# A change to a kernel

A Trainium2 kernel in raw Bass. Each change is traced through the code before it is run; then its result is given, and at the end why.

## The inputs

From the reference program:

~~~python
D_MODEL = 1024
BATCH = 1
SEQ = 512
DEPTH = 1
MIX_WIDTH = D_MODEL
HEAD_DIM = 64
NSA_HEADS = 8
NSA_KV_GROUPS = 2
HEADS_PER_GROUP = NSA_HEADS // NSA_KV_GROUPS
NSA_WIDTH = NSA_HEADS * HEAD_DIM
KV_WIDTH = NSA_KV_GROUPS * HEAD_DIM
CONV_WIDTH = MIX_WIDTH - NSA_WIDTH
CONV_GROUPS = CONV_WIDTH // HEAD_DIM
CONV_K = 3
CMP_STRIDE = 16
CMP_BLOCK = 2 * CMP_STRIDE
CMP_HIDDEN = 128
SLC_BLOCK = 64
SLC_TOPK = 8
WINDOW = 256
Q_BLOCK = 64
FORCE_BONUS = 1.0e4
N_BUCKETS = 32
MAX_DISTANCE = 128
MEM_HEADS = 4
MEM_HEAD_DIM = 64
MEM_WIDTH = MEM_HEADS * MEM_HEAD_DIM
MEM_LEN = 256
FFN_HIDDEN = -(-8 * D_MODEL // (3 * 256)) * 256
RMS_EPS = 1e-6
NEG_INF = -1e30
IN_SIZES = (NSA_WIDTH,) + (KV_WIDTH,) * 6 + (3 * NSA_HEADS,) + (CONV_WIDTH,) * 3
IN_WIDTH = sum(IN_SIZES)
IN_SPLITS = tuple(int(s) for s in np.cumsum(IN_SIZES)[:-1])
CHUNK = 64
LEFT_CHUNKS = 8
A_HEADS = 8
A_HEAD_DIM = 64
A_WIDTH = A_HEADS * A_HEAD_DIM
REL_CLIP = 128
B_HEADS = 4
B_HEAD_DIM = 128
def setup_inputs(seed=0):
    out = dict(first_inputs(seed))
    for name, value in second_inputs(seed + 1).items():
        if name != "x":
            out[name + "_2"] = value
    return out
def setup_inputs(seed=0):
    import zlib
    import numpy as np
    out = dict(_drawn_inputs(seed))
    spreads = {}
    factors = {'b_ada_2': 6.157,
     'norm1_g_2': 8.0,
     'conv_w_2': 4.907,
     'conv_b_2': 64.0,
     'b_igate_2': 64.0,
     'b_fgate_2': 5.329,
     'rel_bias_2': 8.0,
     'mlstm_norm_g_2': 22.005,
     'norm2_g_2': 8.0,
     'final_g_2': 7.875}
    for name, (base, spread) in spreads.items():
        noise = np.random.default_rng([zlib.crc32(name.encode()), seed]).standard_normal(out[name].shape)
        drawn = base * np.exp(spread * noise) if base else spread * noise
        out[name] = __import__('jax').numpy.asarray(drawn.astype(out[name].dtype))
    for name, factor in factors.items():
        out[name] = (out[name] * factor).astype(out[name].dtype)
    return out
~~~

## The kernel

This version passes the check below. Parts that the changes do not touch are left out, as marked.

~~~python
from contextlib import ExitStack
import math
import numpy as np
import concourse.bass as bass
from concourse import mybir
F32 = mybir.dt.float32
F32R = mybir.dt.float32r
U32 = mybir.dt.uint32
ALU = mybir.AluOpType
ACT = mybir.ActivationFunctionType
AX = mybir.AxisListType
P = 128
T = 512
NT = T // P
D = 1024
KD = D // P
NH, HD = 8, 64
# ... lines 18 to 23 left out
RING = 4
# ... lines 25 to 28 left out
NE = 128
JB = 8
NB = NE // JB
TD = T - P
ND = NT - 1
NC = 112
GT = 16
# ... lines 36 to 42 stand in the diff
NEGATED = 8
GR = 7
GC = 6
WS = 4
AS = 4
PS = 4
LAST = 4
# ... lines 50 to 54 left out
    at = 0
# ... lines 56 to 64 left out
C_ID, C_ONE, C_IOTA, C_SEL, C_TRI, C_ROW = 0, 128, 256, 384, 896, 1024
N_CONST = 1025
# ... lines 67 to 166 left out
def build(nc, weights, x_in, mem_in, smalls_in, consts_in, sel_in, win_in, cmp_in, band_in, out):
    ctx = ExitStack()
    with ctx:
        def sb(name, shape, dt=F32):
            return ctx.enter_context(nc.sbuf_tensor(name, shape, dt))
        def sem(name):
            return ctx.enter_context(nc.semaphore(name))
# ... lines 174 to 176 left out
        ring = sb("ring", [P, RING, D])
# ... lines 178 to 181 left out
        const = sb("const", [P, N_CONST])
# ... lines 183 to 198 left out
        def at(first, *dims):
            n = int(np.prod(dims))
            assert first + n <= ARENA, (first, dims)
            v = arena[:, first:first + n]
            names = " ".join("abcd"[:len(dims)])
            return v if len(dims) == 1 else v.rearrange(
                f"p ({names}) -> p {names}", **{"abcd"[k]: dims[k] for k in range(len(dims))})
# ... lines 206 to 230 left out
        h_split = split("h_split", h_base, 0, 2, KD, T)
# ... lines 232 to 277 left out
        chosen = kept[:, :, 0:3 * P]
# ... lines 279 to 291 left out
        row_of = at(5760, 2, PICKS)
        gsum = at(6016, 2, NT, PH)
        chosenT = at(18432, 2, TD)
        row_at = at(19584, 2, PICKS).bitcast(U32)
        dots = at(19840, PICKS)
        gate0 = at(19968, PICKS)
        coef = at(20096, PICKS)
        gathered_rows = at(21056, GR, D)
        hot1 = at(0, HOT, P)
# ... lines 301 to 308 stand in the diff
        few_rows = at(15104, P)[P - XC:P]
        gblk = at(0, 2, TD // GT, JB * GT)
        act_in = at(8192, AS, TD)
        weighed = at(10240, 2, TD)
        p_split = split("weighted_split", arena_base, 11264, PS, 2, TD)
# ... lines 314 to 322 stand in the diff
        HEAD_BANK = (4, 5, 2, 3)
        gate_row = bank[5][:, P:P + TD]
        ident = const[:, C_ID:C_ID + P]
        ones = const[:, C_ONE:C_ONE + P]
        iota = const[:, C_IOTA:C_IOTA + P]
        rowmask = const[:, C_ROW:C_ROW + 1]
# ... lines 329 to 342 left out
        tile_loaded = [sem(f"tile_loaded{n}") for n in range(RING)]
# ... lines 344 to 431 left out
        score_out = sem("score_out")
        best_ready = sem("best_ready")
        best_exp = sem("best_exp")
        chosen_ready = sem("chosen_ready")
        chosen_turned = sem("chosen_turned")
        chosen_out = sem("chosen_out")
        rows_ready = sem("rows_of_picks_ready")
        x_rows = sem("x_rows_in_bank")
        few_spread = sem("x_of_few_tokens_by_group")
        few_moved = sem("rows_and_dots_of_few_tokens_moved")
        gathered = [sem(f"rows_gathered{n}") for n in range(GR)]
        gather_used = sem("gathered_rows_used")
        dots_gelu = sem("dots_gelu")
# ... lines 445 to 451 left out
        staged = sem("staged")
        stored = [sem("gates_stored0"), sem("gates_stored1")]
        g_loaded = [sem("gates_loaded0"), sem("gates_loaded1")]
        w_hi_ready = sem("w_hi_ready")
        w_lo_ready = sem("w_lo_ready")
        w_lo_odd = sem("w_lo_of_odd_late_tiles_ready")
# ... lines 458 to 526 left out
        def wait(eng, semaphore, value):
            if not isinstance(value, int) or value > 0:
                eng.wait_ge(semaphore, value)
# ... lines 530 to 534 left out
        block = ctx.enter_context(nc.Block())
        n_tiles = weights.shape[0]
        BEFORE = n_tiles - 3 * NE - 2
        assert BEFORE == len(KINDS)
        def freed(n):
            kind = KINDS[n]
            return {"S": w_ready, "R": raw_used, "A": ada_used}[kind], KINDS[:n + 1].count(kind)
# ... lines 542 to 568 stand in the diff
            return NE + e
# ... lines 570 to 578 stand in the diff
                sp.dma_start(ring[:, slot, :], weights[n]).then_inc(tile_loaded[slot], 16)
            def load_x(k):
                sp.dma_start(xT[:, k, :], x_in[k]).then_inc(x_loaded[k], 16)
            load_x(1)
            load(0, 0)
            load_x(3)
            load(1, 1)
            load_x(5)
            load_x(7)
            for n in range(2, BEFORE):
                if n >= RING:
                    sp.wait_ge(*freed(n - RING))
                if n == BEFORE - 16:
# ... lines 592 to 594 left out
                load(n, n % RING)
            def tile(e):
                sp.wait_ge(*(freed(BEFORE + e - RING) if e < RING else low_made(e - RING)))
                load(BEFORE + e, (BEFORE + e) % RING)
# ... lines 599 to 601 left out
            def act_back(e):
                wait(sp, weighed_ready, e - AS + 1)
                sp.dma_start(act_in[:, e % AS, 0:TU], acts_dram[e]).then_inc(act_loaded[e % AS], 16)
            def gates(b, c):
                wait(sp, weighed_ready, (b - 1) * JB)
# ... lines 607 to 610 left out
            for e in range(NE):
                if e == FIRST_SPREAD + BATCHES + 4:
                    for n in range(2):
                        sp.wait_ge(stored[n], 16 * (TD // GT // 2))
                    sp.wait_ge(hot_used, TD)
# ... lines 616 to 622 left out
                elif e == FEW_ROWS_AT + 1:
                    sp.wait_ge(few_moved, 16)
                    sp.dma_start(few_row_at, turned_dram[0]).then_inc(few_moved, 16)
                elif e == FEW_DOTS_AT:
                    sp.wait_ge(gather_used, CC)
                    sp.dma_start(turned_dram[1], few_dots).then_inc(few_moved, 16)
                elif e == FEW_DOTS_AT + 1:
                    sp.wait_ge(few_moved, 48)
                    sp.dma_start(few_gelu, by_token[1]).then_inc(few_moved, 16)
# ... lines 632 to 650 left out
        def _(pool):
# ... lines 652 to 658 left out
            def add_square(idx, k):
# ... lines 660 to 669 left out
                nc.gpsimd.tensor_tensor(sum_, before, sq[:, n % 2, :], ALU.add).then_inc(sq_summed, 1)
            half = [slice(g * HD, (g + 1) * HD) for g in range(2)]
            def attention_parts():
# ... lines 673 to 681 left out
                for g in range(2):
                    nc.gpsimd.tensor_tensor(k_low[half[g], :], qk[half[g], 6, :], k_twice[half[g], g, :],
                                            ALU.subtract).then_inc(k_lowered, 1)
# ... lines 685 to 694 left out
            def add_chunks(n, y):
                pool.wait_ge(y_scaled, len(BY_POOL) * (n + 1))
                pool.wait_ge(rstd_for_pool, n + 1)
                for i, k in enumerate(BY_POOL):
                    nc.gpsimd.tensor_tensor(y[:, k, :], y[:, k, :], rstd[:, :], ALU.mult).then_inc(y_multiplied, 1)
                    pool.wait_ge(y_multiplied, len(BY_POOL) * n + i + 1)
                    nc.gpsimd.tensor_tensor(xT[:, k, :], xT[:, k, :], y[:, k, :], ALU.add).then_inc(y_added, 1)
            count = 0
            for n, kind in enumerate(KINDS):
# ... lines 704 to 714 left out
                nc.gpsimd.tensor_tensor(w_split[:, (count - 1) % 2, 1, :], ring[:, n % RING, :],
                                        w_split[:, (count - 1) % 2, 0, :], ALU.subtract).then_inc(w_ready, 1)
# ... lines 717 to 724 left out
            def split_low(e):
                pool.wait_ge(w_hi_ready, e + 1)
                w = split_of(e)
                nc.gpsimd.tensor_tensor(w[:, 1, :], ring[:, (BEFORE + e) % RING, :], w[:, 0, :],
                                        ALU.subtract).then_inc(w_lo_ready, 1)
            expert_rows = weights.rearrange("n p d -> (n p) d")
            def gather(j):
                if j == 0:
                    pool.wait_ge(few_moved, 32)
                if j == CC:
                    pool.wait_ge(rows_ready, 2)
                wait(pool, gather_used, j - GR + 1)
                n = j - CC
                pick = row_at[:, n // PICKS, n % PICKS:n % PICKS + 1] if n >= 0 else few_row_at.bitcast(U32)[:, j:j + 1]
                nc.gpsimd.indirect_dma_start(gathered_rows[:, j % GR, :], None, expert_rows,
# ... lines 740 to 746 stand in the diff
                    issued += 1
            assert issued == UP_ROWS + PICKS
            for k in range(1, 4):
                add_square(10, k)
        @block.scalar
        def _(act_e):
            a = nc.scalar
            def link(ins, n=[0]):
                n[0] += 1
                ins.then_inc(act_chain, 1)
                act_e.wait_ge(act_chain, n[0])
            act_e.dma_start(small[:, :], smalls_in).then_inc(smalls_in_sem, 16)
            for k in range(0, KD, 2):
                act_e.dma_start(xT[:, k, :], x_in[k]).then_inc(x_loaded[k], 16)
                if k == 2:
                    act_e.dma_start(const[:, :], consts_in).then_inc(consts_in_sem, 16)
# ... lines 763 to 767 left out
            def root(idx, width, free=T):
                act_e.wait_ge(sq_summed, norm_base[idx + 1])
                wait(act_e, normed, plain_norms[idx])
                wait(act_e, low_ready, splits_before(idx))
# ... lines 772 to 796 left out
            def high(name, k, dst, free=T, shift=None):
# ... lines 798 to 802 left out
                a.activation(dst, whole(n)[:, 0:free], ACT.Copy).then_inc(high_ready, 1)
            def raw_high(idx, k, gain):
                a.activation(h_split[:, 0, k, :], xT[:, k, :], ACT.Copy, scale=gain(k)).then_inc(high_ready, 1)
# ... lines 806 to 815 left out
            def cast_upto(upto):
                while w_count[0] < min(upto, len(split_tiles)):
# ... lines 818 to 820 left out
                    act_e.wait_ge(tile_loaded[n % RING], 16 * (n // RING + 1))
# ... lines 822 to 825 left out
                    a.activation(w_split[:, s % 2, 0, :], ring[:, n % RING, :], ACT.Copy).then_inc(w_high, 1)
# ... lines 827 to 840 left out
            def softmax(u0, units, blocks, col, after=None, begun=0):
                for pair in range(units // 2 + 1):
                    for half in range(2):
# ... lines 844 to 847 left out
                        if i >= 0:
# ... lines 849 to 852 left out
                            a.activation(probT[:, u % 2, 0:w], bank[2 + u % 2][:, 0:w],
                                         ACT.Copy).then_inc(probT_ready, 1)
# ... lines 855 to 876 left out
            for kv in range(2):
                act_e.wait_ge(cmp_hidden, kv + 1)
                hidden_ = bank[6 - kv][:, 0:3 * NCMP].rearrange("p (g n) -> p g n", g=3)
                a.activation(pe_sum[:, kv:kv + 1], hidden_[:, 2, 0:1], ACT.Copy).then_inc(cmp_pe_sum, 1)
# ... lines 881 to 889 left out
            for g in range(2):
                rows_ = slice(g * HD, (g + 1) * HD)
                a.activation(kcmp_diag[rows_, g, 0:NCMP], bank[2][rows_, 0:NCMP], ACT.Copy).then_inc(cmp_done, 1)
            for n in range(4):
                rows_ = slice(32 * n, 32 * n + 32)
                a.activation(vcmp_diag[rows_, :, n, :], bank[2][rows_, 128:256].rearrange("p (g d) -> p g d", g=2),
                             ACT.Copy).then_inc(cmp_done, 1)
# ... lines 897 to 926 left out
            for t in range(NT):
# ... lines 928 to 931 left out
                a.activation(probT[:, t % 2, 0:256], bank[2 + t % 2][:, 0:256],
                             ACT.Copy).then_inc(cmp_turned_out, 1)
# ... lines 934 to 936 left out
            def square_rows(t):
                act_e.wait_ge(head_out, G_SEL + t + 1)
                wait(act_e, o_square, t)
# ... lines 940 to 990 left out
            def scale_for_pool(idx, y, gain, k):
                if k in BY_POOL:
                    act_e.wait_ge(sq_ready, norm_base[idx] + k + 1)
                    a.activation(y[:, k, :], y[:, k, :], ACT.Copy, scale=sm(gain, k)).then_inc(y_scaled, 1)
# ... lines 995 to 1042 left out
            for t in range(NT):
# ... lines 1044 to 1046 left out
                a.activation(vb[:, t, :, 0:P], bank[bank_of[j]][:, :].rearrange("p (h d) -> p h d", h=BH),
                             ACT.Copy).then_inc(evac_act, 1)
# ... lines 1049 to 1058 left out
            def take_mrow(h):
# ... lines 1060 to 1063 left out
                a.activation(mrow[h % 2][:, :], bank[4 + h % 2][:, :], ACT.Copy).then_inc(mrow_out, 1)
# ... lines 1065 to 1081 left out
            for n in range(12):
# ... lines 1083 to 1088 left out
                if n == 0:
                    act_e.wait_ge(cols_done, 1)
                    a.activation(tcol[:, 0:32], bank[2][:, 0:32], ACT.Copy).then_inc(cols_out, 1)
# ... lines 1092 to 1117 left out
            for m in range(KD):
                j = first["branch"] + 4 * m
                for g in range(2):
# ... lines 1121 to 1123 left out
                    wait(act_e, full_ready, full_base["y2"] + m if m else 0)
# ... lines 1125 to 1138 left out
            def take_scores(m):
                act_e.wait_ge(score_done, m + 1)
                a.activation(s_all[:, :, m, :], bank[2 + m % 4].rearrange("p (a b) -> p a b", a=NT),
                             ACT.Copy).then_inc(score_out, 1)
# ... lines 1143 to 1150 left out
            def split_high(e):
                n = BEFORE + e
                act_e.wait_ge(tile_loaded[n % RING], 16 * (n // RING + 1))
                if e < NE + 2:
                    wait(act_e, expert_done, e - 1)
                else:
                    act_e.wait_ge(expert_done, max(NE, e - WS + 1))
                a.activation(split_of(e)[:, 0, :], ring[:, n % RING, :], ACT.Copy).then_inc(w_hi_ready, 1)
            def gelu(e):
                act_e.wait_ge(expert_done, e + 1)
                wait(act_e, act_stored[e % 2], 16 * (e // 2))
                a.activation(act[:, e % 2, :], bank[e % 2][:, 0:TU], ACT.Gelu_apprx_tanh).then_inc(gelu_ready, 1)
            def stage_gates(n):
                half, q = n // 4 % 2, n % 4
                act_e.wait_ge(hot_used, 4 * n + 4)
                if q == 0:
# ... lines 1167 to 1173 stand in the diff
                        gates_dram.rearrange("b p g j t -> p b g (j t)")[:, :, n // 4, :],
                        stage[:, half]).then_inc(stored[half], 16)
            act_e.wait_ge(w_used, KINDS.count("S"))
            split_high(0)
            split_high(1)
            def weighted_high(e):
                act_e.wait_ge(weighed_ready, e + 1)
                if e >= PS:
                    act_e.wait_ge(expert_done, NE + e - PS + 1)
                a.activation(p_split[:, e % PS, 0, :], weighed[:, e % 2, :], ACT.Copy).then_inc(p_hi_ready, 1)
            for e in range(NE):
                split_high(e + 2)
                gelu(e)
                if e == 0:
                    act_e.wait_ge(low_ready, split_base[9] + KD)
                    for part in range(2):
# ... lines 1190 to 1198 stand in the diff
                    act_e.wait_ge(best_ready, 1)
                    a.activation(expd, expd, ACT.Exp).then_inc(best_exp, 1)
                if 0 <= e - FIRST_SPREAD < BATCHES:
                    for n in range(2):
                        stage_gates(2 * (e - FIRST_SPREAD) + n)
            for e in range(NE):
                if 0 < e < NE - 1:
                    split_high(NE + e + 1)
                if e == AXPY_FROM - 1:
                    act_e.wait_ge(gather_used, UP_ROWS)
                    a.activation(dots, dots, ACT.Gelu_apprx_tanh).then_inc(dots_gelu, 1)
                if 0 < e < NE - 1:
                    weighted_high(e + 1)
            log_exp_table()
            act_e.wait_ge(gather_used, UP_ROWS + PICKS)
            a.activation(peer_tok[:, 0, :], wide[:, :], ACT.Copy).then_inc(acc_copied, 1)
            for c in range(2):
# ... lines 1216 to 1219 left out
                for t in range(ND):
                    a.activation(peer_tok[:, 1 + t, c * T:(c + 1) * T], bank[OUT_BANK[c][t]][:, :],
                                 ACT.Copy).then_inc(peer_copied, 1)
# ... lines 1223 to 1227 left out
        def _(dve):
            v = nc.vector
            chain = [0]
            def link(ins):
                chain[0] += 1
                ins.then_inc(dve_chain, 1)
                dve.wait_ge(dve_chain, chain[0])
# ... lines 1235 to 1240 left out
            def value(name, k, make, free=T):
                n = split_base[name] + k
                wait(dve, low_ready, n - 1)
                make(k, whole(n)[:, 0:free]).then_inc(full_ready, 1)
            def low(name, k, dst, free=T, shift=None):
                n = split_base[name] + k
                dve.wait_ge(high_ready, n + 1)
                if shift is not None:
                    v.scalar_tensor_tensor(out=dst(1), in0=whole(n)[:, 0:free], scalar=shift(k), in1=dst(0),
                                           op0=ALU.add, op1=ALU.subtract).then_inc(low_ready, 1)
                    return
                v.tensor_tensor(dst(1), whole(n)[:, 0:free], dst(0), ALU.subtract).then_inc(low_ready, 1)
# ... lines 1253 to 1258 left out
            def norm(idx, src, dst, gain, free=T, shift=None, add=False):
# ... lines 1260 to 1266 left out
                for k in range(NORMS[idx]):
                    one = v.scalar_tensor_tensor(out=src(k) if add else dst(k), in0=src(k), scalar=gain(k),
                                                 in1=rstd[:, 0:free], op0=ALU.mult, op1=ALU.mult)
                    if add:
                        link(one)
                        v.tensor_tensor(dst(k), dst(k), src(k), ALU.add).then_inc(normed, 1)
                    else:
                        one.then_inc(normed, 1)
            def times_gain(tile_, gain, done):
                dve.wait_ge(tile_loaded[tile_ % RING], 16 * (tile_ // RING + 1))
# ... lines 1277 to 1286 left out
            def raw_low(idx, k, gain):
                dve.wait_ge(high_ready, split_base[idx] + k + 1)
                v.scalar_tensor_tensor(out=h_split[:, 1, k, :], in0=xT[:, k, :], scalar=gain(k), in1=h_split[:, 0, k, :],
                                       op0=ALU.mult, op1=ALU.subtract).then_inc(low_ready, 1)
# ... lines 1291 to 1296 left out
            def add_output(idx, y, gain, banks):
                mine = [k for k in range(KD) if not (idx in SHARED and k in BY_POOL)]
                dve.wait_ge(rstd_ready, idx + 1)
                for i, k in enumerate(mine):
# ... lines 1301 to 1305 left out
                    v.tensor_tensor(xT[:, k, :], xT[:, k, :], product_, ALU.add).then_inc(
# ... lines 1307 to 1312 left out
            def leave(group, heads, col, where, gate=None, adds=None, scaled=False):
# ... lines 1314 to 1327 left out
                part = sq[:, 1, 0:heads * HD].rearrange("p (h d) -> p h d", h=heads)
                link(v.tensor_tensor(part, o, by, ALU.mult))
                dve.wait_ge(head_out, adds + 1)
                v.tensor_tensor(where, where, part, ALU.add).then_inc(head_out, 1)
# ... lines 1332 to 1355 left out
            def pair_tokens(j, kv):
                dve.wait_ge(proj_done, j + 1)
                for g in range(2):
                    rows_ = slice(g * HD, (g + 1) * HD)
# ... lines 1360 to 1415 left out
            def query_low(n):
                g, m = n % 2, n // 2
                dve.wait_ge(q_high, n + 1)
                v.tensor_tensor(q_split[half[1 - g], m + 4 * g, :], qk[half[g], m, 2 * P:T],
                                q_split[half[g], m + 4 * g, :], ALU.subtract).then_inc(q_low, 1)
# ... lines 1421 to 1430 left out
            for t in range(NT):
# ... lines 1432 to 1437 left out
                v.tensor_tensor(x, x, low_.unsqueeze(2).to_broadcast([P, NH, 32]),
                                ALU.subtract).then_inc(cmp_shifted, 1)
# ... lines 1440 to 1472 left out
            for c in range(4):
                dve.wait_ge(o_high, c + 1)
                v.scalar_tensor_tensor(out=merged[:, 1, c, :], in0=bank[(6, 7, 2, 3)[c]][:, :],
                                       scalar=sm("gn_nsa", c), in1=merged[:, 0, c, :],
                                       op0=ALU.mult, op1=ALU.subtract).then_inc(o_low, 1)
# ... lines 1478 to 1493 left out
            def ada_tile(c):
                n = ada_at[c]
                dve.wait_ge(tile_loaded[n % RING], 16 * (n // RING + 1))
# ... lines 1497 to 1500 left out
                if c % KD == 0:
                    wait(dve, ada_done, c // KD)
# ... lines 1503 to 1525 left out
            v.tensor_tensor(mod[:, :], bank[6][:, 0:48], sm("b_ada", 0, 48), ALU.add).then_inc(mod_ready, 1)
# ... lines 1527 to 1557 left out
            v.tensor_scalar(row_f, row_f, sm("b_if", 1, 1, BH), None, ALU.add).then_inc(f_row, 1)
# ... lines 1559 to 1564 left out
            v.tensor_tensor(row_f, row_a, row_i, ALU.add).then_inc(rows_m, 1)
# ... lines 1566 to 1568 left out
            def head_square(h):
# ... lines 1570 to 1572 left out
                v.tensor_reduce(den[:, 4 * h:4 * h + 4], head_sq, AX.X, ALU.add).then_inc(hb_sq, 1)
# ... lines 1574 to 1578 left out
            for i in range(BH * NT + 1):
                if i < BH * NT:
# ... lines 1581 to 1585 left out
                    v.tensor_tensor(wdiag[:, i % 2, :], mrow[h % 2][:, s * P:(s + 1) * P],
                                    const[:, C_TRI:C_TRI + P], ALU.add).then_inc(diag_ready, 1)
# ... lines 1588 to 1633 left out
            for m in range(KD):
# ... lines 1635 to 1641 left out
                value("y2", m, lambda k, out_: v.tensor_tensor(out_, gate_ab[:, 2, :], gate_ab[:, 3, :], ALU.add))
                if m:
                    low("y2", m - 1, lambda part: y2_split[:, part, m - 1, :])
            low("y2", KD - 1, lambda part: y2_split[:, part, KD - 1, :])
            for k in range(8):
                j = first["w_out2"] + k
                dve.wait_ge(proj_done, j + 1)
                v.scalar_tensor_tensor(out=xT[:, k, :], in0=bank[bank_of[j]][:, :], scalar=mod[:, 16 + k:17 + k],
                                       in1=xT[:, k, :], op0=ALU.mult, op1=ALU.add).then_inc(evac_dve, 1)
                if k == KD - 2:
                    whole_copy(1)
            dve.wait_ge(evac_dve, taken(first["w_out2"] + 7)[1])
            norm(9, lambda k: xT[:, k, :], lambda part, k: h_split[:, part, k, :], lambda k: gmod[:, 8 + k:9 + k],
                 shift=lambda k: mod[:, 24 + k:25 + k])
            whole_scale(1)
            def each(n, op):
                for g in range(n):
                    one = op(g)
# ... lines 1660 to 1670 stand in the diff
                    dot(dotted[0])
                    dotted[0] += 1
            def between(t):
                if dotted[0] < TOP_DOTS // ND * SEARCH_ORDER.index(t):
                    dots_to(dotted[0] + 1)
            for pair in range(8):
                dve.wait_ge(score_out, 2 * pair + 2)
# ... lines 1678 to 1689 left out
            for t in SEARCH_ORDER:
# ... lines 1691 to 1726 left out
                for half in range(2):
# ... lines 1728 to 1733 left out
                    one = v.tensor_reduce(chosen[:, t, half * P:(half + 1) * P],
                                          eqs.rearrange("p h k a -> p (h k) a"), AX.X, ALU.add)
                    if t == SEARCH_ORDER[-1] and half:
# ... lines 1737 to 1740 left out
                if t == 0:
                    for n, base in enumerate((BEFORE + 2 * NE, BEFORE + NE)):
                        link(v.tensor_scalar(row_of[:, n, :], chosen[:, 0, P:2 * P], float(P), float(base * P),
                                             ALU.mult, ALU.add))
                        link(v.tensor_tensor(row_of[:, n, :], row_of[:, n, :], chosen[:, 0, 0:P], ALU.add))
                    v.tensor_copy(row_at, row_of).then_inc(rows_ready, 1)
                if t == SEARCH_ORDER[0]:
                    link(v.tensor_scalar(few_row_of, chosen[P - XC:P, t, P:2 * P], float(P), float((BEFORE + 2 * NE) * P),
                                         ALU.mult, ALU.add))
                    link(v.tensor_tensor(few_row_of, few_row_of, chosen[P - XC:P, t, 0:P], ALU.add))
                    v.tensor_copy(few_rows.bitcast(U32), few_row_of).then_inc(rows_ready, 1)
            dots_to(TOP_DOTS)
            dve.wait_ge(best_exp, 1)
            for t in range(NT):
                one = v.tensor_reduce(gsum[:, 0, t, :], by_head(expd[:, t]), AX.X, ALU.add)
            link(one)
            link(v.reciprocal(gsum[:, 1], gsum[:, 0]))
            for t in range(NT):
# ... lines 1759 to 1771 stand in the diff
                v.tensor_copy(chosenT[:, :, t * P:(t + 1) * P],
                              bank[2 + t][:, 0:2 * P].rearrange("p (a b) -> p a b", a=2)).then_inc(chosen_out, 1)
# ... lines 1774 to 1779 stand in the diff
                                     for x in (chosenT[:, 0], chosenT[:, 1], gate_row))
                wait(dve, hot_used, HB * (batch - 1))
                wait(dve, hot_ready, batch - 1)
                v.tensor_tensor(hot2[:, slot, :], places, column, ALU.is_equal).then_inc(column_ready, 1)
# ... lines 1784 to 1792 stand in the diff
                rows_ = gathered_rows[:, n % GR, :]
                if j == 0:
                    v.tensor_scalar(wide[:, :], rows_, coef[:, 0:1], None, ALU.mult).then_inc(gather_used, 1)
                    return
                dve.wait_ge(gather_used, n)
                v.scalar_tensor_tensor(out=wide[:, :], in0=rows_, scalar=coef[:, j:j + 1], in1=wide[:, :],
                                       op0=ALU.mult, op1=ALU.add).then_inc(gather_used, 1)
            def weigh(e):
# ... lines 1801 to 1803 left out
                dve.wait_ge(act_loaded[e % AS], 16 * (e // AS + 1))
                wait(dve, p_lo_ready, e - 1)
                by_group = lambda x: x.rearrange("p (g t) -> p g t", t=GT)
                v.tensor_tensor(by_group(weighed[:, e % 2, :]), by_group(act_in[:, e % AS, :]),
                                gblk[:, b % 2, :, j * GT:(j + 1) * GT], ALU.mult).then_inc(weighed_ready, 1)
            def weighted_low(e):
# ... lines 1810 to 1820 stand in the diff
            odd_low(NE + 1)
            weighted_low(1)
            summed = 0
            for e in range(2, NE, 2):
                dve.wait_ge(w_hi_ready, NE + e + 1)
                if e == AXPY_FROM:
                    dve.wait_ge(dots_gelu, 2)
                    link(v.tensor_tensor(coef, dots, gate0, ALU.mult))
                dots_to(dots_by(e))
                while summed < axpys_by(e):
# ... lines 1831 to 1836 left out
                odd_low(NE + e + 1)
            assert summed == PICKS
            for k in range(KD):
                dve.wait_ge(peer_turned, k + 1)
                v.scalar_tensor_tensor(out=xT[:, k, :], in0=bank[2 + k % 2][:, :], scalar=mod[:, 40 + k:41 + k],
                                       in1=xT[:, k, :], op0=ALU.mult, op1=ALU.add).then_inc(x3_ready, 1)
# ... lines 1843 to 1845 left out
        def _(pe):
            mm = nc.tensor.matmul
# ... lines 1848 to 1851 left out
            def weight():
                n = tile[0]
                tile[0] += 1
                if KINDS[n] == "R":
                    pe.wait_ge(tile_loaded[n % RING], 16 * (n // RING + 1))
# ... lines 1857 to 1876 left out
            def sum_over_partitions(idx, between=None):
# ... lines 1878 to 1884 left out
                mm(bank[7][:, :], ones, sq[:, last_square % 2, :], start=False, stop=True).then_inc(sq_summed, 2)
# ... lines 1886 to 1972 left out
            def score_rest(u, w, q, k):
                mm(bank[S_BANK[u % 4]][:, 0:w], q, k, start=False, stop=True).then_inc(qk_done, 1)
# ... lines 1975 to 2019 left out
            def turn_chosen(t):
                pe.wait_ge(chosen_ready, t + 1)
# ... lines 2022 to 2024 left out
                last.then_inc(chosen_turned, 1)
# ... lines 2026 to 2098 left out
            def selected_rest(i):
                t, h = nsa_unit(i)
                rows_ = slice(h // 4 * HD, h // 4 * HD + HD)
# ... lines 2102 to 2175 left out
            mm(bank[7][:, 0:NM], ones, mem_acc, start=True, stop=True).then_inc(sq_summed, 1)
# ... lines 2177 to 2291 left out
            def m_row(h):
                wait(pe, mrow_out, h - 1)
# ... lines 2294 to 2359 left out
            for m in range(KD):
# ... lines 2361 to 2368 left out
                dense(1, h_split)
# ... lines 2370 to 2379 left out
            def scores(m):
                pe.wait_ge(*taken(first["pq"] + m))
                wait(pe, score_out, m - 3)
# ... lines 2383 to 2385 left out
                last.then_inc(score_done, 1)
            for m in range(1, 16):
                w = weight()
                project(tile_chunks(w, h_split), ready=after_split(9) if m == 1 else None)
                release(1)
                if m == 1:
# ... lines 2392 to 2427 stand in the diff
                    pe.wait_ge(chosen_out, 2 * ND)
                if 0 <= e - FIRST_SPREAD < BATCHES:
                    for n in range(2):
                        spread(2 * (e - FIRST_SPREAD) + n)
            def down(e, c):
                pe.wait_ge(*low_made(NE + e))
                pe.wait_ge(p_lo_ready, e + 1)
                w = [split_of(NE + e)[:, part, c * T:(c + 1) * T] for part in range(2)]
                for t in range(ND):
                    if e == 0 and c == 1 and t == 1:
                        pe.wait_ge(gelu_ready, NE)
                    p = [p_split[:, e % PS, part, t * P:(t + 1) * P] for part in range(2)]
                    last = products(bank[OUT_BANK[c][t]][:, :], p, w, e == 0, e == NE - 1)
                last.then_inc(*((expert_done, 1) if c else (half_done, 1)))
            def turn_out(k):
# ... lines 2443 to 2446 left out
                for t in range(NT):
                    last = nc.tensor.transpose(bank[2 + k % 2][:, t * P:(t + 1) * P], peer_tok[:, t, k * P:(k + 1) * P], ident)
                last.then_inc(peer_turned, 1)
            pe.wait_ge(staged, TD // 4)
# ... lines 2451 to 2467 left out
            mm(bank[7][:, :], ones, square_sum_in(10), start=True, stop=False).then_inc(sq_summed, 1)
# ... lines 2469 to 2497 left out
~~~

## The check

Each version is built for the chip and then run in the instruction-level simulator with its race detector on. The run must end, and the outputs must be finite and agree with the reference within bounds. A version can fail by a data race, a semaphore race, a deadlock, NaN or inf, wrong values, a read of memory that it has not written, or a refusal by the build. The simulator fills memory that was never written with NaN and refuses most reads of bytes that still belong to an earlier tile. The race detector takes semaphore waits and drains, with what follows from them, as order. Queue order serves between TensorE's matmuls and transposes, except in the row-tile case below; on another engine it does not order a compute instruction's write after an earlier compute instruction's read, whatever the distance. It also counts as data races, when nothing orders them, two engines on one PSUM bank and 32-partition quadrant, reads included; two matmuls from different row tiles of one tiling mode into one bank and quadrant; and two Pool instructions in which different Q7 cores both read or both write the same 16 partitions, the cores being counted from each operand's start partition. A wait on an engine's compute instruction covers its earlier compute instructions. Most reads of SBUF or PSUM bytes last written under another tensor's name are refused, padding included.

## Change 1, to the kernel above

~~~diff
--- before.py
+++ after.py
@@ -36,7 +36,7 @@
 HOT = 16
 HB = 8
 PICKS = 128
-XC = 32
+XC = 64
 CC = PICKS * XC // P
 TU = TD - XC
 UP_ROWS = CC + PICKS
@@ -301,8 +301,8 @@
         hot2 = at(2048, HOT, P)
         stage = at(4096, 2, NB, GT * JB)
         act = at(20224, 2, TU)
-        few_row_at = at(20928, CC)
-        few_dots = at(20960, CC)
+        few_row_at = at(20864, CC)
+        few_dots = at(20928, CC)
         few_wide = at(6144, 2, KD, P)
         few_gelu = at(14848, P)[P - XC:P]
         few_row_of = at(14976, P)[P - XC:P]
@@ -314,9 +314,7 @@
         peer_tok = at(0, NT, D)
         late_split = split("late_weight_split", h_base, 0, WS, 2, D)
         bank = [ctx.enter_context(nc.psum_tensor(f"bank{n}", [P, T], F32)) for n in range(2)]
-        few_x = ctx.enter_context(nc.psum_tensor("bank2_and_3", [P, 2 * T], F32))
-        bank += [few_x[:, 0:T], few_x[:, T:2 * T]]
-        bank += [ctx.enter_context(nc.psum_tensor(f"bank{n}", [P, T], F32)) for n in range(4, 6)]
+        bank += [ctx.enter_context(nc.psum_tensor(f"bank{n}", [P, T], F32)) for n in range(2, 6)]
         wide = ctx.enter_context(nc.psum_tensor("bank6_and_7", [P, 2 * T], F32))
         bank += [wide[:, 0:T], wide[:, T:2 * T]]
         OUT_BANK = ((2, 3, 4), (5, 0, 1))
@@ -542,27 +540,37 @@
         SEARCH_ORDER = (3, 0, 1, 2)
         TOP_DOTS = 36
         BATCHES = TD // HB
-        FIRST_SPREAD = 56
-        SPREAD_DOTS = TOP_DOTS + BATCHES * 3 // 2
-        UP_DOTS = SPREAD_DOTS + 20
-        AXPY_FROM = 26
-        FEW_ROWS_AT = 11
-        FEW_DOTS_AT = 47
+        FIRST_SPREAD = 61
+        FEW_LAST = 18
+        FEW_GAP = 3
+        SPREAD_DOTS = 96
+        UP_DOTS = SPREAD_DOTS + 24
+        ODD_FROM = FIRST_SPREAD + BATCHES
+        AXPY_FROM = 46
+        FEW_ROWS_AT = 12
+        FEW_DOTS_AT = FIRST_SPREAD + FEW_LAST + 2
+        assert ODD_FROM % 2
+        def dots_in_spread(batch):
+            if batch <= FEW_LAST + FEW_GAP:
+                return min(TOP_DOTS + (batch + 1) * 3 // 2, CC)
+            return min(CC + (batch - FEW_LAST - FEW_GAP) * 5 // 4, SPREAD_DOTS)
+        assert dots_in_spread(FEW_LAST) == CC and dots_in_spread(BATCHES - 1) == SPREAD_DOTS
         def dots_by(e):
-            return min(UP_DOTS + e // 2 * 8 // 3, UP_ROWS)
+            return min(UP_DOTS + e // 2 * 10 // 3, UP_ROWS)
         def axpys_by(e):
-            return min(max((e - AXPY_FROM) // 2 + 1, 0) * 8 // 3, PICKS)
+            return min(max((e - AXPY_FROM) // 2 + 1, 0) * 10 // 3, PICKS)
         assert dots_by(AXPY_FROM - 2) == UP_ROWS and axpys_by(NE - 4) == PICKS
         def gather_after(j):
-            if j < GR:
-                return 15 + j * 2 // 3
             n = j - GR
             if n < TOP_DOTS:
-                return 18 + n
+                return 16 + j * 10 // 9
             if n < SPREAD_DOTS:
-                return FIRST_SPREAD + 1 + (n - TOP_DOTS) * 2 // 3
+                batch = 0
+                while dots_in_spread(batch) < n + 1:
+                    batch += 1
+                return FIRST_SPREAD + 1 + batch
             if n < UP_DOTS:
-                return FIRST_SPREAD + BATCHES + n - SPREAD_DOTS
+                return FIRST_SPREAD + BATCHES + 1 + (n - SPREAD_DOTS) * 3 // 4
             e = 2
             while dots_by(e) + axpys_by(e) < n + 1:
                 e += 2
@@ -570,9 +578,9 @@
         def split_of(e):
             return w_split[:, e % 2] if e < NE + 2 else late_split[:, e % WS]
         def low_made(e):
-            if e < NE:
+            if e < ODD_FROM:
                 return w_lo_ready, e + 1
-            return (w_lo_odd if e % 2 else w_lo_ready), (e - NE) // 2 + 1 + (0 if e % 2 else NE)
+            return (w_lo_odd, (e - ODD_FROM) // 2 + 1) if e % 2 else (w_lo_ready, ODD_FROM + (e - ODD_FROM + 1) // 2)
         @block.sync
         def _(sp):
             def load(n, slot):
@@ -740,7 +748,7 @@
                                              bass.IndirectOffsetOnAxis(ap=pick, axis=0)).then_inc(gathered[j % GR], 16)
             issued = 0
             for e in range(2 * NE):
-                if e < NE or e % 2 == 0:
+                if e < ODD_FROM or e % 2 == 0:
                     split_low(e)
                 while issued < UP_ROWS + PICKS and gather_after(issued) <= e:
                     gather(issued)
@@ -1167,7 +1175,7 @@
                     wait(act_e, stored[half], 16 * (n // 8))
                 a.activation(
                     stage[:, half].rearrange("p b (j t) -> p (b j) t", t=GT)[:, :, 4 * q:4 * q + 4],
-                    bank[2 + n % 3][:, :].rearrange("p (t k) -> p k t", t=4), ACT.Copy).then_inc(staged, 1)
+                    bank[2 + n % 2][:, :].rearrange("p (t k) -> p k t", t=4), ACT.Copy).then_inc(staged, 1)
                 if q == 3:
                     act_e.wait_ge(staged, n + 1)
                     act_e.dma_start(
@@ -1190,9 +1198,10 @@
                         a.activation(few_wide[:, part].rearrange("p k (t g) -> p k t g", t=XC),
                                      h_split[:, part, :, T - XC:T].bitcast(F32).unsqueeze(3).to_broadcast(
                                          [P, KD, XC, P // XC]), ACT.Copy).then_inc(few_spread, 1)
-                if e in (NE - 4, NE - 3):
-                    weighted_high(e - (NE - 4))
-                if e == FIRST_SPREAD - 4:
+                if e == NE - 2:
+                    weighted_high(0)
+                    weighted_high(1)
+                if e == FEW_DOTS_AT + 2:
                     act_e.wait_ge(few_moved, 64)
                     a.activation(few_gelu, few_gelu, ACT.Gelu_apprx_tanh).then_inc(dots_gelu, 1)
                 if e == FIRST_SPREAD - 3:
@@ -1660,11 +1669,13 @@
                 link(one)
             def dot(j):
                 if j == 0:
+                    dve.wait_ge(x_rows, 1)
+                if j == CC:
                     dve.wait_ge(x_rows, 2)
                 dve.wait_ge(gathered[j % GR], 16 * (j // GR + 1))
                 rows_ = gathered_rows[:, j % GR, :]
-                x, n = (few_x, few_dots[:, j:j + 1]) if j < CC else (wide, dots[:, j - CC:j - CC + 1])
-                v.tensor_tensor_reduce(rows_, rows_, x[:, :], 1.0, 0.0, ALU.mult, ALU.add, n).then_inc(gather_used, 1)
+                n = few_dots[:, j:j + 1] if j < CC else dots[:, j - CC:j - CC + 1]
+                v.tensor_tensor_reduce(rows_, rows_, wide[:, :], 1.0, 0.0, ALU.mult, ALU.add, n).then_inc(gather_used, 1)
             dotted = [0]
             def dots_to(n):
                 while dotted[0] < n:
@@ -1759,13 +1770,10 @@
                 gates_ = chosen[:, t, 2 * P:3 * P] if t else gate0
                 one = v.tensor_tensor(by_head(gates_), by_head(expd[:, t]),
                                       gsum[:, 1, t, :].unsqueeze(2).to_broadcast([P, PH, TOPK]), ALU.mult)
-                if t in (1, 2):
+                if t:
                     one.then_inc(chosen_ready, 1)
                 else:
                     link(one)
-                if t == SEARCH_ORDER[0]:
-                    dve.wait_ge(dots_gelu, 1)
-                    v.tensor_tensor(gates_[P - XC:P], gates_[P - XC:P], few_gelu, ALU.mult).then_inc(chosen_ready, 1)
             for t in range(ND):
                 dve.wait_ge(chosen_turned, t + 1)
                 v.tensor_copy(gate_row[:, t * P:(t + 1) * P], bank[2 + t][:, 2 * P:3 * P]).then_inc(chosen_out, 1)
@@ -1774,6 +1782,11 @@
             dve.wait_ge(chosen_out, 2 * ND)
             whole_batch = [P, HB, P]
             places = bank[5][:, 0:P].unsqueeze(1).to_broadcast(whole_batch)
+            def odd_low(e):
+                dve.wait_ge(w_hi_ready, e + 1)
+                w = split_of(e)
+                v.tensor_tensor(w[:, 1, :], ring[:, (BEFORE + e) % RING, :], w[:, 0, :],
+                                ALU.subtract).then_inc(w_lo_odd, 1)
             for batch in range(BATCHES):
                 slot = slice(batch % 2 * HB, (batch % 2 + 1) * HB)
                 row, column, gate = (x[:, batch * HB:(batch + 1) * HB].unsqueeze(2).to_broadcast(whole_batch)
@@ -1784,9 +1797,21 @@
                 v.tensor_tensor(hot1[:, slot, :], places, row, ALU.is_equal)
                 dve.wait_ge(column_ready, batch + 1)
                 v.tensor_tensor(hot2[:, slot, :], hot2[:, slot, :], gate, ALU.mult).then_inc(hot_ready, 1)
-                dots_to(TOP_DOTS + (batch + 1) * 3 // 2)
+                dots_to(dots_in_spread(batch))
+                if batch == FEW_LAST + 7:
+                    dve.wait_ge(dots_gelu, 1)
+                    few_gates = chosen[P - XC:P, SEARCH_ORDER[0], 2 * P:3 * P]
+                    v.tensor_tensor(few_gates, few_gates, few_gelu, ALU.mult).then_inc(chosen_ready, 1)
+                elif batch == FEW_LAST + 12:
+                    dve.wait_ge(chosen_turned, ND + 1)
+                    link(v.tensor_copy(gate_row[:, TU:TD], bank[4][:, 0:XC]))
             link(v.memset(act_in[:, :, TU:TD], 1.0))
-            dots_to(UP_DOTS)
+            for e in range(ODD_FROM, NE):
+                if e % 2:
+                    odd_low(e)
+                while dotted[0] < UP_DOTS and gather_after(dotted[0]) <= e - 2:
+                    dot(dotted[0])
+                    dotted[0] += 1
             def axpy(j):
                 n = UP_ROWS + j
                 dve.wait_ge(gathered[n % GR], 16 * (n // GR + 1))
@@ -1810,11 +1835,6 @@
                 dve.wait_ge(p_hi_ready, e + 1)
                 v.tensor_tensor(p_split[:, e % PS, 1, :], weighed[:, e % 2, :], p_split[:, e % PS, 0, :],
                                 ALU.subtract).then_inc(p_lo_ready, 1)
-            def odd_low(e):
-                dve.wait_ge(w_hi_ready, e + 1)
-                w = split_of(e)
-                v.tensor_tensor(w[:, 1, :], ring[:, (BEFORE + e) % RING, :], w[:, 0, :],
-                                ALU.subtract).then_inc(w_lo_odd, 1)
             weigh(0)
             weigh(1)
             weighted_low(0)
@@ -2392,36 +2412,38 @@
                     pe.wait_ge(keys_loaded, 32)
                 scores(m - 1)
             scores(15)
-            for k in range(KD):
-                for part in range(2):
-                    last = mm(wide[:, k * P:(k + 1) * P], h_split[:, part, k, 0:P].bitcast(F32), ident,
-                              start=(part == 0), stop=(part == 1))
-            last.then_inc(x_rows, 1)
+            def x_to_rows(x):
+                for k in range(KD):
+                    for part in range(2):
+                        last = mm(wide[:, k * P:(k + 1) * P], x(part, k), ident, start=(part == 0), stop=(part == 1))
+                last.then_inc(x_rows, 1)
             def up(e):
                 wait(pe, gelu_ready, e - 1)
-                pe.wait_ge(w_lo_ready, e + 1)
+                pe.wait_ge(*low_made(e))
                 for k in range(KD):
                     w = [w_split[:, e % 2, part, k * P:(k + 1) * P] for part in range(2)]
                     x = [h_split[:, part, k, P:P + TU] for part in range(2)]
                     last = products(bank[e % 2][:, 0:TU], w, x, k == 0, k == KD - 1)
                 last.then_inc(expert_done, 1)
             def spread(n):
-                wait(pe, staged, n - 2)
+                wait(pe, staged, n - 1)
                 if n % (HB // 4) == 0:
                     pe.wait_ge(hot_ready, n * 4 // HB + 1)
                 for t in range(4 * n, 4 * n + 4):
-                    mm(bank[2 + n % 3][:, (t % 4) * P:(t % 4 + 1) * P], hot1[:, t % HOT, :], hot2[:, t % HOT, :],
+                    mm(bank[2 + n % 2][:, (t % 4) * P:(t % 4 + 1) * P], hot1[:, t % HOT, :], hot2[:, t % HOT, :],
                        start=True, stop=True).then_inc(hot_used, 1)
             for e in range(NE):
                 up(e)
                 if e == 2:
                     pe.wait_ge(few_spread, 2)
-                    pe.wait_ge(score_out, 16)
-                    for k in range(KD):
-                        for part in range(2):
-                            last = mm(few_x[:, k * P:(k + 1) * P], few_wide[:, part, k, :], ident, start=(part == 0),
-                                      stop=(part == 1))
-                    last.then_inc(x_rows, 1)
+                    x_to_rows(lambda part, k: few_wide[:, part, k, :])
+                if e == FIRST_SPREAD + FEW_LAST + 1:
+                    pe.wait_ge(gather_used, CC)
+                    x_to_rows(lambda part, k: h_split[:, part, k, 0:P].bitcast(F32))
+                if e == FIRST_SPREAD + FEW_LAST + 9:
+                    pe.wait_ge(chosen_ready, ND + 1)
+                    nc.tensor.transpose(bank[4][:, 0:XC], chosen[P - XC:P, SEARCH_ORDER[0], 2 * P:3 * P],
+                                        const[P - XC:P, C_ID + P - XC:C_ID + P]).then_inc(chosen_turned, 1)
                 if e == FIRST_SPREAD - 1:
                     for t in range(ND):
                         turn_chosen(t)
~~~

### Trace

1. The diff, hunk by hunk.
 - XC 32→64, so CC=64, TU=320, UP_ROWS=192.
 - `few_row_at` and `few_dots` move in the arena.
 - `few_x` goes; banks 2 and 3 become single tensors.
 - Schedule constants, `dots_in_spread`, `gather_after`, `dots_by`, `axpys_by`, `low_made` change.
 - Pool drops odd `split_low` from e=109; DVE `odd_low` takes them.
 - Spread and staging rotate over banks 2,3 (`n % 2`).
 - ACT: `weighted_high(0)`, `(1)` at e=126; few gelu at e=83.
 - `dot` always reads `wide`, with x_rows 1, then 2.
 - Few gates are multiplied in batch 25, transposed by PE at e=88 into bank 4, copied in batch 30 into bank 5.
 - PE fills `wide` at e=2 and e=80.

2. Space and shapes. `act` is 20224+2·320=20864; `few_row_at` 20864..20928; `few_dots` 20928..20992; `gathered_rows` starts at 21056. `few_wide` is 2·8·128=2048, 6144..8192, unchanged. The picks of few tokens are 64·128=8192=128·CC. `few_wide` splits t=64, g=2. The DRAM views are left out. Start partition 64 is shared by `few_gates`, `few_gelu` and the identity slice, so operands agree. PSUM still holds eight banks. No clash in these.

3. Asserts. `dots_in_spread(18)`=36+19·3//2=64=CC. Batch 47: 64+26·5//4=96. ODD_FROM=109 is odd. `dots_by(44)`=min(120+73,192)=192. `axpys_by(124)`=min(40·10//3,128)=128. All hold.

4. Can `wide` be overwritten while in use? First fill at e=2 follows `few_spread` 2. The removed `score_out` 16 wait protected banks 2,3 only; scores use banks 2..5 and `wide` is 6,7, formerly filled earlier without it. The second fill has `pe.wait_ge(gather_used, CC)`, so dots 0..63 are complete; dot 64 waits `x_rows` 2. `h_split[..., 0:P]` is still live at e=80, since `late_split` starts after `expert_done` NE. The axpy overwrite follows `dots_gelu` 2, which follows `gather_used` 192. Closed.

5. Does the e=80 fill deadlock? Dot 63 is in batch 18, whose DVE work waits `hot_used` 8·17=136, met by PE spreads at e=77. Its gather j=63 has n=56, batch 13 (36+21=57), so Pool e=75. PE at 80 has already done spreads through batch 18. DVE reaches dot 64 in batch 22 (64+1·5//4=65) and has then made hot_ready 23. No cycle.

6. Few dots round trip. SP e=81 waits `gather_used` 64, e=82 waits `few_moved` 48 and brings it to 64. ACT e=83 waits 64. While SP sits at 81, DVE needs only PE to e=77 and ACT staging 31 at e=76, whose `split_high(78)` needs tile 78. The tile loading line in the loop is left out, but tiles through the seventies precede this on any in-order loop. DVE batch 25 then waits `dots_gelu` 1. ACT reaches 83 with `expert_done` 84; PE e=83 and earlier needs hot_ready at most 23. DVE batch 25 itself needs `hot_used` 192, i.e. spread batch 23 at e=84, which needs staged up to 46, given by ACT e=83. The order 83, 84, then batch 25's wait is acyclic.

7. Gates of few tokens. `if t:` now gives chosen_ready 1,2,3 for t=1,2,3; the product gives 4. PE waits t+1 in `turn_chosen`, then ND+1=4 at e=88, after batch 25. Before e=88 PE needs hot_ready 26 for spread batch 26−1=25 and 27 for batch 26 at e=87; DVE reaches both after its batch 25 product, with no dependence on e=88. DVE batch 30 waits chosen_turned 4; its own `hot_used` 232 needs e=89, after the transpose. The write over `chosen` follows DVE's wait on `chosen_turned` 3, so PE's old read is covered.

8. Bank 4. The old `turn_chosen(2)` result was copied before `chosen_out` 6, which PE awaits at e=60. Spreads no longer touch bank 4. The transpose is a 64-row tile writing [128,64], with no other row tile of that mode in the bank. `down(0,0)` writes bank 4 only after `staged` 96, which needs hot_ready for batch 47, behind the linked batch 30 copy. The destination is bank 5 columns 448..512, tokens 320..383, first read in batch 40. One PSUM input, fp32 output: legal.

9. Is `chosen` intact in batch 25? `kept` is declared in a left-out line. Printed neighbours are `hot1` 0..2048, `hot2` ..4096, `stage` ..8192, `chosenT` from 18432. The separate `gate0` hints that `kept` dies at some time, but nothing printed places it under hot or stage. This stays open and is not a finding.

10. Spread rotation. `spread(n)` waits staged n−1, meaning stage n−2, the last reader of bank 2+n%2. For n=2 that is staged 1. ACT reads n after hot_used 4n+4. Correct for two banks.

11. Odd tiles. `low_made(109)`=(odd,1), 110→w_lo_ready 109+1=110, 111→odd 2, 128→119 (109+10 evens), 129→odd 11 (ten from 109..127, then NE+1). Pool skips exactly the odd ones. DVE's write to part 1 follows `w_hi_ready`, which follows `expert_done` e−1, so the previous use of the slot is over. `odd_low(127)` needs ACT e=125, before ACT's weighed wait at 126. Fine.

12. Gather ring of seven. In the up tail, gather j=103 (n=96) at Pool e=110 waits dot 96, done by DVE in e=109 (`gather_after(96)`=104≤107). Dot 119 has n=112, gather at 122, run at e=124; so UP_DOTS 120 is reached. Dot 102 has gather at 109, run at 111; Pool waits for it at 114. In the down phase dots per step are 3 or 4 (2 in the last, at e=44), and a dot's slot was freed at least two steps (e−4) before. The final return of `gather_after` is `NE + e`; DVE at step e has already seen w_hi_ready NE+e+1, so Pool can advance to about that tile. Early part: gather 35 at 16+38=54, and dots through 35 precede `best_exp`, whose ACT step is e=58; gather 42 at e=62 waits dot 35. No block.

13. ACT at e=126 waits weighed_ready 1 and 2. DVE does `weigh(0)`, `weigh(1)` after `odd_low(127)` without needing p_hi; ACT then makes p_hi for `weighted_low(0)`, and `split_high(129)` at e=127 serves `odd_low(NE+1)`. SP reaches 113 for hot and stored waits after ACT's last stage at e=108. Consistent.

14. Weighing: no printed line gives a race, cycle or wrong count. The riskiest new access is the late read and write of `chosen`, closed for order by `chosen_turned` and `chosen_ready` 4; its location is not printed. The forecast is a pass, with residual risk in that placement and in the left-out SP loop.

Verdict before the run: it passes the check (chance of passing: 72 in 100).

### Result

The version passed the check. It also gave the right result on a Trainium2 chip.

## Why change 1 passed

A near version deadlocked:

~~~text
DeadlockException: Deadlock detected!
simulate(): machine quiescent with 9 timeline(s) still parked — deadlock:
  Core 0: ACT waits for DVE, DVE waits for ACT.
  Core 0: ACT is stuck at I-6962 (Activation, kernel.py:1191): weighed_ready (Sem252) is 0 and must be >= 1. DVE I-10816 (TensorTensor, kernel.py:1831) would add 1, but comes 2 instructions after I-10813, where DVE is stuck; 127 more instructions would add to it.
  Core 0: DVE is stuck at I-10813 (TensorTensor, kernel.py:1787): w_hi_ready (Sem241) is 127 and must be >= 128. ACT I-6965 (Activation, kernel.py:1166) would add 1, but comes 2 instructions after I-6962, where ACT is stuck; 128 more instructions would add to it.
[cut]
~~~

From that version to this one:

~~~diff
--- before.py
+++ after.py
@@ -1199,6 +1199,7 @@
                                      h_split[:, part, :, T - XC:T].bitcast(F32).unsqueeze(3).to_broadcast(
                                          [P, KD, XC, P // XC]), ACT.Copy).then_inc(few_spread, 1)
-                if e in (NE - 4, NE - 3):
-                    weighted_high(e - (NE - 4))
+                if e == NE - 2:
+                    weighted_high(0)
+                    weighted_high(1)
                 if e == FEW_DOTS_AT + 2:
                     act_e.wait_ge(few_moved, 64)
~~~

The tightest place is the hand-over on ACT and DVE at the end of the up phase. Odd low halves now come from DVE, and `for e in range(ODD_FROM, NE)` ends with `odd_low(127)`, which waits `w_hi_ready` 128. Only after it do `weigh(0)` and `weigh(1)` raise `weighed_ready`.

ACT issues `split_high(0)`, `split_high(1)`, then `split_high(e + 2)` in each trip. In the near version `weighted_high(0)` stood in trip 124, behind `split_high(126)`, when `w_hi_ready` was 127. It waited for `weighed_ready` 1. The message shows exactly this: DVE has 127 and needs 128, ACT has 0 and needs 1, and each increment lies behind the other's blocked wait.

`if e == NE - 2:` moves both calls to trip 126. `split_high(127)` and `split_high(128)` are then already issued, so `odd_low(127)` can finish. `weigh(0)` and `weigh(1)` need no `p_hi_ready`, and they precede `weighted_low(0)` and `odd_low(NE + 1)`. The latter needs `w_hi_ready` 130, given by `split_high(129)` in trip 127, after both weighted copies.

The deciding rule is that a wait may not stand before, in its own queue, the increment that its producer's queue needs first. It follows from the printed code and the message. The simulator and the chip both ran this version correctly.

The trace in hindsight. The forecast was right. Step 11 decided it: `odd_low(127)` needs ACT's trip 125, before the weighed wait in 126. Step 13 added that `weigh(0)` and `weigh(1)` need no `p_hi_ready`.

Step 7 is false in "DVE reaches both after its batch 25 product": `hot_ready` 26 is raised in batch 25 before the product, and only 27 comes after it. The absence of a cycle stands.

Step 6 rested on the left-out tile-loading line. Step 9 left open where `kept` lies. The pass shows that none of these breaks the run, including the late read of `chosen`.

To carry over. When work such as `odd_low` moves to another engine's queue, list for each blocking wait at the phase change which increments stand behind it in the same queue, and check with counts that the producer does not need one of them first.
